# A change to a kernel

A Trainium2 kernel in raw Bass. Each change is traced through the code before it is run; then its result is given, and at the end why.

## The inputs

From the reference program:

~~~python
D_MODEL = 1024
BATCH = 1
SEQ = 1024
DEPTH = 1
DEC_BATCH = 8
DEC_SEQ = 1
PAST_LEN = 2048
PAGE_SIZE = 128
NSA_HEADS = 8
NSA_KV_HEADS = 2
NSA_GROUP = NSA_HEADS // NSA_KV_HEADS
HEAD_DIM = 64
ROPE_DIM = HEAD_DIM // 4
ROPE_THETA = 500000.0
CMP_BLOCK = 32
CMP_STRIDE = 16
SEL_BLOCK = 64
SEL_TOPN = 16
WINDOW = 512
Q_BLOCK = 128
FORCE_BONUS = 1000.0
N_NSA_ROWS = 4
DN_HEADS = 4
DN_HEAD_DIM = 128
DN_WIDTH = DN_HEADS * DN_HEAD_DIM
DN_CONV = 4
DN_CHUNK = 64
N_GROUPS = 4
EXPERTS_PER_GROUP = 8
N_EXPERTS = N_GROUPS * EXPERTS_PER_GROUP
TOP_K = 2
D_EXPERT = 512
MOE_BLOCK = 128
EPS = 1e-6
NSA_Q_COLS = NSA_HEADS * HEAD_DIM
NSA_KV_COLS = NSA_KV_HEADS * HEAD_DIM
SPLIT_SIZES = (NSA_Q_COLS,) + (NSA_KV_COLS,) * 6 + (NSA_HEADS * 3, 3 * DN_WIDTH, DN_HEADS, DN_HEADS, DN_WIDTH, D_MODEL, D_MODEL)
IN_COLS = sum(SPLIT_SIZES)
kernel_name = 'hybrid_nsa_gdn_hmoe_step'
~~~

The reference program's inputs, by name, type and shape:

~~~text
x_prompt: float32 [1, 1024, 1024]
x_sample: float32 [8, 1, 1024]
cache_nsa: float32 [1, 160, 128, 4, 2, 64]
page_table: int32 [8, 16]
state_win: float32 [1, 8, 512, 2, 2, 64]
state_dn_conv: float32 [1, 8, 3, 1536]
state_dn_S: float32 [1, 8, 4, 128, 128]
norm_mix: float32 [1, 1024]
w_in: float32 [1, 1024, 5408]
q_norm: float32 [1, 64]
k_norm: float32 [1, 3, 64]
cmp_pos: float32 [1, 2, 32, 64]
w_cmp: float32 [1, 2, 32, 64, 64]
dn_conv_w: float32 [1, 4, 1536]
dn_A_log: float32 [1, 4]
dn_dt_bias: float32 [1, 4]
dn_norm: float32 [1, 128]
w_proj_a: float32 [1, 512, 1024]
w_proj_b: float32 [1, 512, 1024]
w_out: float32 [1, 1024, 1024]
norm_ffn: float32 [1, 1024]
w_router_g: float32 [1, 1024, 4]
b_router_g: float32 [1, 4]
w_router_e: float32 [1, 1024, 32]
b_router_e: float32 [1, 32]
w_gate: float32 [1, 32, 1024, 512]
w_up: float32 [1, 32, 1024, 512]
w_down: float32 [1, 32, 512, 1024]
~~~

## The kernel

This version passes the check below. Parts that the changes do not touch are left out, as marked.

~~~python
from contextlib import ExitStack
import numpy as np
import concourse.bass as bass
from concourse import mybir
BF16 = mybir.dt.bfloat16
F32 = mybir.dt.float32
I32 = mybir.dt.int32
ALU = mybir.AluOpType
ACT = mybir.ActivationFunctionType
AX = mybir.AxisListType
P = 128
D = 1024
KD = D // P
TP = 1024
TS = 8
TT = TP + TS
NT = TP // P
# ... lines 18 to 21 left out
NH, NKV, HD = 8, 2, 64
ROT = 8
DH, DD = 4, 128
DW = DH * DD
NE, NG, EPG = 32, 4, 8
# ... lines 27 to 34 left out
MAXBLK = 53
# ... lines 36 to 39 left out
RAB, RZ, RW = 1304, 1312, 1824
def constants():
    cols, where, at = [], {}, 0
# ... lines 43 to 89 left out
CONST, WHERE = constants()
# ... lines 91 to 95 left out
    def at(self, name, offset, shape, dt=F32):
        self.n += 1
        return self.nc.alloc_sbuf_tensor_at(f"{name}_{self.n}", shape, dt, offset=offset)
# ... lines 99 to 110 left out
class Region:
    def __init__(self, L, start, end):
        self.L, self.start, self.end = L, start, end
    def __call__(self, name, shape, dt=F32):
        size = int(np.prod(shape[1:])) * (2 if dt == mybir.dt.bfloat16 else 4)
        r = self.L.at(name, self.start, shape, dt)
        self.start += (size + 31) // 32 * 32
        assert self.start <= self.end, (name, self.start, self.end)
        return r
BASE = 16512
A_HT = BASE
A_CONST = A_HT + KD * TT * 4
A_OB = A_CONST + ((CONST.shape[1] * 4 + 31) // 32) * 32
A_R = A_OB + DH * TT * 4
A_RS = A_R + NT * RW * 4
A_DN = A_RS + RW * 4
A_OA = A_DN + 12 * TT * 4
A_FREE = A_OA + DH * TT * 4
A_QT = A_DN
A_KT = A_QT + 4 * TT * 4
# ... lines 131 to 137 stand in the diff
class Steps:
    def __init__(self, engine, semaphore):
        self.engine, self.semaphore, self.n = engine, semaphore, 0
    def __call__(self, ins):
        self.n += 1
        ins.then_inc(self.semaphore, 1)
        self.engine.wait_ge(self.semaphore, self.n)
def block_project(nc, L, PS, C, constants_in, table, x_p, x_s, norm_gain, w_in, hT, R, Rs, dnT, state_conv, conv_w, A_log, dt_bias, q_norm, k_norm, state_win, ab_p, ab_s,
                  out_conv_p, out_conv_s, kv_p, kv_s, win_p, win_s):
    NC = 12
    NR = 4 + 3 * TS
    ctx = ExitStack()
    with ctx:
# ... lines 151 to 155 left out
        par_loaded, gain_loaded, act_step, dve_step, qsq_done, qss_done, mean_done, r_done, gain_ready, x_done, xg_done, rope_done, stored = map(
            sem, ("par_loaded", "gain_loaded", "act_step", "dve_step", "qsq", "qss", "mean", "r", "gain", "x", "xg", "rope", "stored"))
        x_loaded = [sem(f"x_loaded{i}") for i in range(4)]
# ... lines 159 to 161 left out
        N = Region(L, A_DN, A_OA)
        x4, junk, xn, rms, rs, ng = (N(n, [P] + d) for n, d in (("x", [4, D]), ("junk", [D]), ("xn", [2, D]), ("rms", [16]), ("rs", [16]), ("norm_gain", [KD])))
        sizes = [P] * NT + [TS]
        HEAD = WHERE["ones"][0]
        w = [L.at("w0", A_OB, [P, KD, 512]), L.at("w1", A_OA, [P, KD, 512])]
        wv = w_in.rearrange("(k p) n -> p k n", p=P)
        F = Region(L, A_FREE, A_END - 512)
# ... lines 169 to 173 left out
        gain = F("q_gain", [P, 3, HD])
# ... lines 175 to 179 left out
        tail = L.at("conv_tail", A_RS, [P, NC * P])[32:43, :]
# ... lines 181 to 184 left out
        for c, (pieces, at) in enumerate(loads):
            width = sum(b - a for a, b in pieces)
            first.append(len(units))
            if at is not None:
                for t in (range(NT + 1) if c < 6 else (NT, *range(NT))):
                    n = P if t < NT else TS
                    dst = R[:, t, at:at + width] if t < NT else Rs[0:TS, at:at + width]
                    if at == 0:
                        dst = dst.rearrange("p (j g d) -> p g j d", g=NKV, d=HD)
                    units.append((c, n, width, None, t, dst))
# ... lines 195 to 205 left out
        Z = 6
# ... lines 207 to 212 left out
        norm_at = {first[Z] + 3 + k: range(4 * k, 4 * k + 4) for k in range(6)}
# ... lines 214 to 219 left out
        def _(sp):
# ... lines 221 to 227 left out
            def tile(t):
                if t >= 4:
                    sp.wait_ge(xn_ready, t - 3)
                src = x_p[0, t * P:(t + 1) * P, :] if t < NT else x_s[:, 0, :]
                sp.dma_start(x4[0:sizes[t], t % 4, :], src).then_inc(x_loaded[t % 4], 16)
# ... lines 233 to 244 left out
            sp.dma_start(gain[:, 0, :], q_norm.unsqueeze(0).to_broadcast([P, HD])).then_inc(gain_loaded, 16)
            sp.dma_start(gain[:, 1, :], k_norm[0].unsqueeze(0).to_broadcast([P, HD])).then_inc(gain_loaded, 16)
            sp.dma_start(gain[:, 2, :], k_norm[1].unsqueeze(0).to_broadcast([P, HD])).then_inc(gain_loaded, 16)
# ... lines 248 to 261 left out
        def _(pe):
# ... lines 263 to 296 left out
            def turn(t):
# ... lines 298 to 301 left out
                for k in range(KD):
# ... lines 303 to 317 left out
            for i, (c, m_rows, n, m, t, _) in enumerate(units):
# ... lines 319 to 325 left out
                for k in range(KD):
# ... lines 327 to 334 left out
                    ins = nc.tensor.matmul(PS[i % 4][0:m_rows, 0:n], lhsT, rhs, start=(k == 0), stop=(k == KD - 1))
# ... lines 336 to 351 left out
        def _(act):
# ... lines 353 to 364 left out
            def square(t):
                n = sizes[t]
                act.wait_ge(x_loaded[t % 4], 16 * (t // 4 + 1))
# ... lines 368 to 372 left out
            for i, (c, m_rows, n, m, t, dst) in enumerate(units):
                act.wait_ge(mm_done, i + 1)
                s = PS[i % 4][0:m_rows, 0:n]
                if i in sample_units:
                    s, dst = PS[i % 4][:, 0:n], parts[:, 0:n]
# ... lines 378 to 381 left out
                nc.scalar.copy(dst, s).then_inc(act_copied, 1)
# ... lines 383 to 400 left out
        def _(pool):
            pool.wait_ge(head_loaded, 16)
            for t, n in enumerate(sizes):
                pool.wait_ge(squares_done, t + 1)
                pool.tensor_scalar(rms[0:n, t:t + 1], rms[0:n, t:t + 1], 1.0 / D, EPS, ALU.mult, ALU.add).then_inc(msq_done, 1)
# ... lines 406 to 421 left out
            for c, n, x in cases:
                pool.wait_ge(x_done, c + 1)
                for i, (at, h, slot) in enumerate(GROUPS):
                    ins = nc.gpsimd.tensor_tensor(heads(x, at, h), heads(x, at, h), gain[0:n, i:i + 1, :].to_broadcast([n, h, HD]), ALU.mult)
# ... lines 426 to 433 left out
        def _(dve):
# ... lines 435 to 532 left out
            nc.vector.tensor_scalar(gain[:, 0, :], gain[:, 0, :], HD ** -0.5, None, ALU.mult).then_inc(gain_ready, 1)
# ... lines 534 to 551 left out
def block_delta(nc, L, PS, C, dnT, ab, S_out):
    ctx = ExitStack()
    with ctx:
# ... lines 555 to 564 left out
        t, u = Region(L, A_OA, A_END - 512), Region(L, A_OB, A_R)
# ... lines 566 to 568 left out
        Wb, Bf, X = (t(n, C4) for n in ("W", "B_first", "X"))
# ... lines 570 to 901 left out
def block_delta_sample(nc, L, PS, C, state_S, dnT, ab_s, Os, S_out):
    ctx = ExitStack()
    with ctx:
# ... lines 905 to 909 left out
        t = Region(L, A_OA, A_OS)
# ... lines 911 to 988 left out
def block_gate_compress(nc, L, PS, C, dnT, Os, R, Rs, dn_norm, obT, gates_p, gates_s, qT, kT, cmp_pos, w_cmp, cpos, kv_cmp):
    ctx = ExitStack()
    with ctx:
        sem = L.signals.named("h_")
        gain_loaded, silu_done, zg_done, sq_done, ss_done, mean_done, r_done, y_done, y_tp_done, ob_copied, dve_step = map(
            sem, ("gain", "silu", "zg", "sq", "ss", "mean", "r", "y", "y_tp", "ob_copied", "dve_step"))
# ... lines 995 to 998 left out
        T = Region(L, A_FREE, A_OS)
        sq, y, gain = T("h_sq", [P, 2, DH, P]), T("h_y", [P, 2, DH, P]), T("h_gain", [P, P])
# ... lines 1001 to 1009 left out
        def _(sp):
# ... lines 1011 to 1016 left out
            sp.dma_start(gain[:, :], dn_norm.unsqueeze(0).to_broadcast([P, P])).then_inc(gain_loaded, 16)
# ... lines 1018 to 1032 left out
        def _(pool):
# ... lines 1034 to 1041 left out
            for c, n, o, z in tiles:
                pool.wait_ge(silu_done, c + 1)
                nc.gpsimd.tensor_tensor(z, z, gain[0:n, :].unsqueeze(1).to_broadcast([n, DH, P]), ALU.mult).then_inc(zg_done, 1)
# ... lines 1045 to 1131 left out
def load_pair_weights(nc, engine, w_cmp, W, loaded):
    for i in range(2):
        for t in range(2):
            for a in range(2):
                engine.dma_start(W[64 * t:64 * t + 64, i, :, a, :],
                                 w_cmp[i, 16 * a:16 * a + 16].rearrange("(q t) d e -> t d q e", t=2)[t]).then_inc(loaded, 16)
def block_cmp_norm(nc, L, PS, C, k_gain, n, B, kc, kcT, base, end, bank=0, values=None):
    ctx = ExitStack()
    with ctx:
        sem = L.signals.named(f"r{B}_")
        loaded, mean_done, r_done, k_ready, tp_done, copied, dve_step = map(sem, ("loaded", "mean", "r", "k_ready", "tp", "copied", "dve_step"))
        T = Region(L, base, end)
        gain = T("r_gain", [P, HD])
# ... lines 1145 to 1150 left out
        def _(sp):
            sp.dma_start(gain[:, :], k_gain.unsqueeze(0).to_broadcast([P, HD])).then_inc(loaded, 16)
# ... lines 1153 to 1163 left out
        def _(dve):
# ... lines 1165 to 1171 left out
            step(nc.vector.tensor_tensor(x, x, gain[0:n, :].unsqueeze(1).to_broadcast([n, 2 * B, HD]), ALU.mult))
# ... lines 1173 to 1191 left out
def block_attend_prompt(nc, L, PS, C, qT, kT, kcT, kv_cmp, R, gates, oaT):
# ... lines 1193 to 1195 left out
    with ctx:
# ... lines 1197 to 1199 left out
        T = Region(L, A_MID - 2 * TT * 4, A_OA)
        T2 = Region(L, A_FREE, A_SMALL)
# ... lines 1202 to 1229 left out
        def at(i, branch, k):
            return (CMP, SEL + k * P, WINB + (k - window(i)) * P)[branch]
# ... lines 1232 to 1255 left out
        def _(pe):
            def score(u, k):
# ... lines 1258 to 1260 left out
                for piece in seg[k]:
# ... lines 1262 to 1264 left out
                    for part in piece:
# ... lines 1266 to 1347 left out
        def _(dve):
            step = Steps(dve, dve_step)
            def maxima(u, k):
# ... lines 1351 to 1354 left out
                for piece in seg[k]:
                    dve.wait_ge(s_done, n + 1)
                    for part in piece:
# ... lines 1358 to 1421 left out
        def _(act):
            def exps(u, k):
# ... lines 1424 to 1430 left out
                for piece in seg[k]:
                    job = 3 * u + max((3, 1, 2)[part[0]] for part in piece)
# ... lines 1433 to 1435 left out
                    for part in piece:
# ... lines 1437 to 1453 left out
def load_keys(queue, cache, pages, stage, key_loaded, s):
    for p in range(HP):
        n = HP * s + p
        page = queue.value_load(pages[0:1, n:n + 1], min_val=0, max_val=cache.shape[0] - 1)
        queue.dma_start(stage[s % 3][:, p], cache[bass.ds(page, 1), :, 0:3 * P].rearrange("a t (i c) -> (a t) i c", c=P)).then_inc(key_loaded[s % 3], 16)
class Values:
    def __init__(self, nc, L, cache, pages):
# ... lines 1461 to 1464 left out
        self.tail = L.at("v_tail", A_SMALL - 1024, [P, 2, P])
        self.stage = [L.at(f"v_stage{i}", A_DN + 12288 * i, [P, n, P]) for i, n in enumerate((14, 24, 24))]
        self.pairs = L.at("v_pairs", A_R + 8192, [P, 32, P])
        self.weights = L.at("v_weights", A_R, [P, 16, P])
        homes = ((self.early, 0), (self.pairs, 16), (self.weights, 48), (self.tail, 64), (self.stage[1], 66), (self.stage[2], 90), (self.stage[0], 114))
        self.home = {first + i: tile[:, i, :] for tile, first in homes for i in range(tile.shape[1])}
    def load(self, queue, loaded, first, end):
        for n in range(first, end):
            page = queue.value_load(self.pages[0:1, n:n + 1], min_val=0, max_val=self.cache.shape[0] - 1)
            queue.dma_start(self.home[n], self.cache[bass.ds(page, 1), :, 3 * P:4 * P].rearrange("a t c -> (a t) c")).then_inc(loaded[n // 64], 16)
def block_window_keys(nc, L, PS, C, state_win, page_table, qT, kT, gates_s, qbd, snew, g64, pages, sw, cache, stage, key_loaded):
    ctx = ExitStack()
    with ctx:
# ... lines 1478 to 1480 left out
        kw = L.at("w_k", A_R, [P, TS, WIN // P, P])
        kwT = L.at("w_kT", A_R + 16384, [P, TS, WIN])
# ... lines 1483 to 1534 left out
def block_cache_keys(nc, L, PS, C, cache, pages, w_cmp, cpos, qbd, kcs, vcs, stage, key_loaded, values):
    ctx = ExitStack()
    with ctx:
# ... lines 1538 to 1540 left out
        X_ = Region(L, A_R, A_RS)
        W = X_("k_w", [P, 2, 8, 2, 64])
        T2 = [X_(f"k_T2{i}", [P, 2, 2, 8, P]) for i in range(2)]
        T3 = [X_(f"k_T3{i}", [P, PAST]) for i in range(2)]
        Y = Region(L, A_DN + 36864, A_OA - 2080)
# ... lines 1546 to 1589 left out
        def _(act):
            load_pair_weights(nc, act, w_cmp, W, w_loaded)
# ... lines 1592 to 1611 left out
        def _(pe):
# ... lines 1613 to 1623 left out
            def compress(b, c):
# ... lines 1625 to 1633 left out
                for q in range(8):
                    ins = nc.tensor.matmul(PS[6][:, c * P:(c + 1) * P], W[:, i, q, :, :].rearrange("p a e -> p (a e)"), T2[b % 2][:, i, g, q, :],
# ... lines 1636 to 1667 left out
def load_gate_weights(queue, w_in, q, wg, g_loaded):
    wv = w_in.rearrange("(k p) n -> p k n", p=P)
    for i, at in enumerate((MA0, MB0)):
        queue.dma_start(wg[q % 3][:, :, i, :], wv[:, :, at + 256 * q:at + 256 * q + 256]).then_inc(g_loaded[q % 3], 16)
def block_attend_sample(nc, L, PS, C, values, state_win, kcsT, vcs, qbd, snew, g64, sw, Rs, oaT, w_in, wg, g_loaded, w_a, wa, wa_loaded):
    ctx = ExitStack()
    with ctx:
# ... lines 1675 to 1680 left out
        X = Region(L, A_R + 40960, A_R + 49152)
        ss = L.at("b_ss", A_R + 49152, [64, PAST + 1])
        PT = L.at("b_PT", A_DN + 7168, [P, NPAGE, 64])
        wT = L.at("b_wT", A_DN + 11264, [P, WIN // P, 64])
        vw = L.at("b_vw", A_R + 24576, [P, TS, WIN // P, P])
# ... lines 1686 to 1692 left out
        def _(sp):
# ... lines 1694 to 1698 left out
            load_gate_weights(sp, w_in, 0, wg, g_loaded)
# ... lines 1700 to 1812 left out
def block_merge(nc, L, PS, C, w_in, w_b, w_out, hT, oaT, obT, mixed, wg, g_loaded, wa, wa_loaded, wo, wo_loaded):
    ctx = ExitStack()
    with ctx:
        sem = L.signals.named("x_")
        wb_loaded, mm_done, sig_done, t_done, m_done = map(sem, ("wb_loaded", "mm", "sig", "t", "m"))
        wb = L.at("x_wb", A_DN, [P, 4, D])
        T = Region(L, A_R + 32768, A_R + 41856)
        sg = [T(f"x_sig{i}", [P, 2, 512]) for i in range(2)]
        units = [(m, t0, n) for m in range(KD) for t0, n in THIRDS]
        block = ctx.enter_context(nc.Block())
        @block.sync
        def _(sp):
            sp.dma_start(wb[:, :, :], w_b.rearrange("(j p) n -> p j n", p=P)).then_inc(wb_loaded, 16)
            for q in range(1, 4):
                if q >= 3:
                    sp.wait_ge(mm_done, 6 * (q - 2))
                load_gate_weights(sp, w_in, q, wg, g_loaded)
            for i in range(2):
                sp.wait_ge(mm_done, 6 * (i + 2))
                sp.dma_start(wo[i][:, :, :], w_out[512 * i:512 * i + 512].rearrange("(k p) n -> p k n", p=P)).then_inc(wo_loaded, 16)
        @block.tensor
        def _(pe):
            for u, (m, t0, n) in enumerate(units):
# ... lines 1836 to 1841 left out
                for i in range(2):
                    for k in range(KD):
                        ins = nc.tensor.matmul(PS[b + i][:, 0:n], wg[q % 3][:, k, i, c:c + P], hT[:, k, t0:t0 + n], start=(k == 0), stop=(k == KD - 1))
# ... lines 1845 to 1857 left out
                    nc.scalar.activation(sg[u % 2][:, i, 0:n], PS[4 * (u % 2) + i][:, 0:n], ACT.Sigmoid).then_inc(sig_done, 1)
        @block.vector
        def _(dve):
            for u, (m, t0, n) in enumerate(units):
                for i in range(2):
                    dve.wait_ge(sig_done, 2 * u + i + 1)
                    nc.vector.tensor_tensor(sg[u % 2][:, i, 0:n], sg[u % 2][:, i, 0:n], PS[4 * (u % 2) + 2 + i][:, 0:n], ALU.mult).then_inc(t_done, 1)
        @block.gpsimd
        def _(pool):
# ... lines 1867 to 1873 stand in the diff
        small_loaded, scaled, zeroed, zero_stored, mm_done, x1_done, sq_done, mean_done, r_done, xn_done, h2_done, tp_done, x1T_done, lg_done, lg_copied, summed = map(
            sem, ("small", "scaled", "zeroed", "zero_stored", "mm", "x1", "sq", "mean", "r", "xn", "h2", "tp", "x1T", "lg", "lg_copied", "summed"))
        x_loaded = [sem("x_loaded0"), sem("x_loaded1")]
        h2_stored = [sem("h2_stored0"), sem("h2_stored1")]
        x1_stored = [sem(f"x1_stored{i}") for i in range(3)]
        Y = Region(L, A_HT, A_CONST)
        x = Y("o_x", [P, 2, D])
        junk = Y("o_junk", [P, D])
# ... lines 1882 to 1895 stand in the diff
        def store(sp, t):
            n = tiles[t][1]
            sp.wait_ge(h2_done, t + 1)
            sp.dma_start(h2_rows[t * P:t * P + n, :], h2p[0:n, t % 2, :]).then_inc(h2_stored[t % 2], 16)
        @block.sync
        def _(sp):
            for t, n in tiles:
                if t >= 2:
                    sp.wait_ge(x1_done, t - 1)
                src = x_p[0, t * P:(t + 1) * P, :] if t < NT else x_s[:, 0, :]
                sp.dma_start(x[0:n, t % 2, :], src).then_inc(x_loaded[t % 2], 16)
                if t == 0:
                    sp.dma_start(gain[:, :], norm_ffn.unsqueeze(0).to_broadcast([P, D])).then_inc(small_loaded, 16)
                    sp.dma_start(gk[:, :], norm_ffn.rearrange("(k p) -> p k", p=P), allow_slow_non_contiguous=True).then_inc(small_loaded, 16)
                    sp.dma_start(wr[:, :, 0:NG], w_rg.rearrange("(k p) n -> p k n", p=P)).then_inc(small_loaded, 16)
                    sp.dma_start(wr[:, :, NG:NG + NE], w_re.rearrange("(k p) n -> p k n", p=P)).then_inc(small_loaded, 16)
                    sp.dma_start(bias[:, 0:NG], b_rg.unsqueeze(0).to_broadcast([P, NG])).then_inc(small_loaded, 16)
# ... lines 1913 to 1918 stand in the diff
            sp.wait_ge(zeroed, 1)
            sp.dma_start(h2_rows[TT:TT + 1, :], zrow[:, :]).then_inc(zero_stored, 16)
            sp.wait_ge(zero_stored, 16)
        @block.tensor
        def _(pe):
            def project(t, n):
                if t >= 2:
                    pe.wait_ge(x1_done, t - 1)
                for half in range(2):
                    for k in range(KD):
                        ins = nc.tensor.matmul(PS[2 * (t % 2) + half][0:n, :], mixed[k][:, t * P:t * P + n], wo[k // 4][:, k % 4, 512 * half:512 * half + 512], start=(k == 0), stop=(k == KD - 1))
                ins.then_inc(mm_done, 1)
            pe.wait_ge(wo_loaded, 32)
            project(0, P)
            for t, n in tiles:
# ... lines 1934 to 1938 left out
                for k in range(KD):
                    ins = nc.tensor.transpose(PS[4 + k // 4][:, (k % 4) * P:(k % 4) * P + n], x1[0:n, t % 3, k * P:(k + 1) * P], C["ident"][0:n, 0:n])
# ... lines 1941 to 1946 left out
                for k in range(KD):
                    ins = nc.tensor.matmul(PS[6 + t % 2][0:n, 0:NG + NE], x1T[:, t % 2, k, 0:n], wr[:, k, :], start=(k == 0), stop=(k == KD - 1))
                ins.then_inc(lg_done, 1)
        @block.vector
        def _(dve):
            nc.vector.memset(zrow[:, :], 0.0).then_inc(zeroed, 1)
            nc.vector.memset(logits[:, NT, :], 0.0).then_inc(zeroed, 1)
            dve.wait_ge(zeroed, 2)
            def copy_logits(t, n):
                dve.wait_ge(lg_done, t + 1)
                nc.vector.scalar_tensor_tensor(logits[0:n, t, :], PS[6 + t % 2][0:n, 0:NG + NE], r[0:n, t:t + 1], bias[0:n, :], ALU.mult, ALU.add).then_inc(lg_copied, 1)
            dve.wait_ge(small_loaded, 96)
            nc.vector.tensor_tensor(wr[:, :, :], wr[:, :, :], gk[:, :].unsqueeze(2).to_broadcast([P, KD, NG + NE]), ALU.mult).then_inc(scaled, 1)
            for t, n in tiles:
                dve.wait_ge(mm_done, t + 1)
                dve.wait_ge(x_loaded[t % 2], 16 * (t // 2 + 1))
# ... lines 1963 to 1966 left out
                for half in range(2):
                    s = slice(512 * half, 512 * half + 512)
                    ins = nc.vector.tensor_tensor(x1[0:n, t % 3, s], PS[2 * (t % 2) + half][0:n, :], x[0:n, t % 2, s], ALU.add)
# ... lines 1970 to 1973 left out
                nc.vector.tensor_scalar(h2[0:n, t % 2, :], x1[0:n, t % 3, :], r[0:n, t:t + 1], None, ALU.mult).then_inc(xn_done, 1)
# ... lines 1975 to 1978 left out
        def _(act):
            for t, n in tiles:
# ... lines 1981 to 1983 left out
                nc.scalar.activation(junk[0:n, :], x1[0:n, t % 3, :], ACT.Square, accum_out=ss[0:n, t:t + 1]).then_inc(sq_done, 1)
                act.dma_start(y_p[t * P:(t + 1) * P, :] if t < NT else y_s, x1[0:n, t % 3, :]).then_inc(x1_stored[t % 3], 16)
# ... lines 1986 to 1992 left out
                act.wait_ge(s, 16 * 3)
        @block.gpsimd
        def _(pool):
            pool.wait_ge(small_loaded, 96)
            for t, n in tiles:
                pool.wait_ge(sq_done, t + 1)
                nc.gpsimd.tensor_scalar(mean[0:n, t:t + 1], ss[0:n, t:t + 1], 1.0 / D, EPS, ALU.mult, ALU.add).then_inc(mean_done, 1)
                pool.wait_ge(mean_done, t + 1)
                nc.gpsimd.tensor_tensor(r[0:n, t:t + 1], mean[0:n, t:t + 1], C["mhalf"][0:n, 0:1], ALU.pow).then_inc(r_done, 1)
# ... lines 2002 to 2022 stand in the diff
    ctx = ExitStack()
    with ctx:
# ... lines 2025 to 2031 stand in the diff
        mx, gi, den = N("mx", 1), N("gi", 1), N("den", 1)
        ga, gb = N("ga", NG), N("gb", NG)
        le, tmp, tmp2 = N("le", NE), N("tmp", NE), N("tmp2", NE)
        oh = [N("oh1", NE), N("oh2", NE)]
        m1, m2, ei = N("m1", 1), N("m2", 1), N("ei", 1)
        A = N("A", NE)
        before = Y("t_before", [P, NT1 + 1, NE])
        ex, w1 = N("ex", 1), N("w1", 1)
        count, over, end, end2, shift, eid128 = (Y("t_" + s, [P, NE]) for s in ("count", "over", "end", "end2", "shift", "eid128"))
# ... lines 2041 to 2045 left out
        Z = Region(L, A_OB + 4096, A_R)
        hot, eq, val = Z("t_hot", [P, 2 * NT1, SLOTS]), Z("t_eq", [P, 2 * NT1, MAXBLK]), Y("t_val", [P, 2 * NT1, 2, MAXBLK])
# ... lines 2048 to 2051 left out
        def _(dve):
# ... lines 2053 to 2125 left out
                ins.then_inc(hot_ready, 1)
            step(V.tensor_tensor(eb[:, :, :], cur[:, :].unsqueeze(1).to_broadcast([P, MAXOVER, NE]), C["blkid"][:, 0:MAXOVER].unsqueeze(2).to_broadcast([P, MAXOVER, NE]), ALU.is_le))
            step(V.tensor_reduce(ebs[:, :], eb[:, :, :], AX.X, ALU.add))
            V.tensor_scalar(blocks[0:1, NE:NE + MAXOVER], ebs[0:1, :], float(NE - 1), None, ALU.min)
            V.tensor_scalar(blocks[0:1, MAXBLK:MAXBLK + 1], cur[0:1, NE - 1:NE], float(NE), None, ALU.add)
            dve.wait_ge(table_done, 1)
            slot = slice(0, SLOTS)
            V.tensor_scalar(tokens[slot, 0:MAXBLK, 0], PS[3][slot, 0:MAXBLK], float(TT), None, ALU.add)
            step(V.tensor_scalar(far[slot, :], PS[3][slot, 0:MAXBLK], float(-TS), 4096.0, ALU.is_lt, ALU.mult))
            V.scalar_tensor_tensor(tokens[slot, 0:MAXBLK, 1], PS[3][slot, 0:MAXBLK], float(TS), far[slot, :], ALU.add, ALU.add)
# ... lines 2136 to 2144 stand in the diff
            nc.scalar.copy(iota[:, :], PS[2][:, 0:SLOTS]).then_inc(iota_ready, 1)
            act.wait_ge(exp_in, 1)
            nc.scalar.activation(ga[:, :, :], ga[:, :, :], ACT.Exp).then_inc(exp_done, 1)
            act.wait_ge(exp_in, 2)
            nc.scalar.activation(ex[:, :, :], ex[:, :, :], ACT.Exp).then_inc(exp_done, 1)
            act.wait_ge(weights_copied, 1)
            for j in range(3):
                nc.scalar.copy(slot_weight[SLOTS:P, :, j], slot_weight[32 * j:32 * j + 32, :, j])
        @block.tensor
        def _(pe):
# ... lines 2155 to 2157 left out
            nc.tensor.matmul(PS[0][:, 0:NE * NT1], C["strictT"], cols(A[:, :, :]), start=True, stop=False)
            nc.tensor.matmul(PS[0][:, 0:NE * NT1], C["ones"], cols(before[:, 0:NT1, :]), start=False, stop=True)
            nc.tensor.matmul(PS[1][:, 0:NE], C["ones"], before[:, NT1, :], start=True, stop=True).then_inc(rank_done, 1)
            for i in range(2 * NT1):
                n = P if i < 2 * NT else TS
                if i % (2 * NT1 // PARTS) == 0:
                    pe.wait_ge(hot_ready, i // (2 * NT1 // PARTS) + 1)
                ins = nc.tensor.matmul(PS[3][0:SLOTS, 0:2 * MAXBLK], hot[0:n, i, :], val[0:n, i, :, :].rearrange("p c b -> p (c b)"), start=(i == 0), stop=(i == 2 * NT1 - 1))
            ins.then_inc(table_done, 1)
def block_experts(nc, L, PS, C, weights, h2_rows, tokens, slot_weight, blocks, y_p, y_s):
# ... lines 2168 to 2174 stand in the diff
        T = Region(L, A_HT, A_CONST)
        x = [T(f"f_x{i}", [P, D]) for i in range(2)]
        xT = [T(f"f_xT{i}", [P, KD, SLOTS]) for i in range(2)]
        sg, a = T("f_sg", [P, 3, P]), T("f_a", [P, 3, P])
        aT = T("f_aT", [P, 3, P])
        out = [T(f"f_out{i}", [P, D]) for i in range(2)]
        gidx, sidx = (T(f"f_idx{i}", [P, 2, 2], I32) for i in range(2))
        NQ = 3 * P
        row = [slice(32 * t, 32 * t + 32) for t in range(4)]
        slot = slice(0, SLOTS)
        block = ctx.enter_context(nc.Block())
        def further(engine, each):
            n = engine.value_load(blocks[0:1, MAXBLK:MAXBLK + 1], min_val=NE, max_val=MAXBLK)
            with ExitStack() as open_tests:
                for b in range(NE, MAXBLK):
                    open_tests.enter_context(engine.If(n > b))
                    each(b)
        @block.sync
# ... lines 2193 to 2199 stand in the diff
                load(b, b % 3, b)
            def each(b):
                load(b, b % 3, sp.value_load(blocks[0:1, b:b + 1], min_val=0, max_val=NE - 1))
            further(sp, each)
        @block.gpsimd
        def _(pool):
            def gather(b):
                pool.indirect_dma_start(out=x[b % 2][slot, :], out_offset=None, in_=h2_rows,
                                        in_offset=bass.IndirectOffsetOnAxis(ap=tokens[slot, b, 0:1], axis=0),
                                        bounds_check=TT if b < 2 else TT - 1, oob_is_err=False).then_inc(x_loaded[b % 2], 16)
            def scatter(b):
                pool.wait_ge(out_act, b + 1)
                pool.wait_ge(out_dve, b + 1)
                if b >= 1:
                    pool.wait_ge(stored[1 - b % 2], 32 * ((b - 1) // 2 + 1))
                for c, y in enumerate((y_p, y_s)):
                    pool.indirect_dma_start(out=y, out_offset=bass.IndirectOffsetOnAxis(ap=tokens[slot, b, c:c + 1], axis=0), in_=out[b % 2][slot, :], in_offset=None,
                                            bounds_check=y.shape[0] - 1, oob_is_err=False, compute_op=ALU.add).then_inc(stored[b % 2], 16)
            gather(0)
            gather(1)
# ... lines 2220 to 2227 stand in the diff
            pool.wait_ge(x_loaded[1], 16 * (NE // 2 + 1))
            def each(b):
# ... lines 2230 to 2237 stand in the diff
            def transpose_rows(b, par, count):
                pe.wait_ge(x_loaded[par], 16 * count)
                if b >= 1:
                    pe.wait_ge(xT_act, b)
                    pe.wait_ge(xT_dve, b)
                for k in range(KD):
                    ins = nc.tensor.transpose(PS[k // 4][:, (k % 4) * SLOTS:(k % 4 + 1) * SLOTS], x[par][slot, k * P:(k + 1) * P], C["ident"][slot, slot])
                ins.then_inc(xt_done, 1)
            def gate_and_up(b, w, par, w_count):
                pe.wait_ge(xT_act, b + 1)
                pe.wait_ge(xT_dve, b + 1)
                pe.wait_ge(gu_loaded[w], 32 * w_count)
                for m, bank in ((wg[w], 2), (wu[w], 3)):
                    for k in range(KD):
                        for t in range(3):
                            nc.tensor.matmul(PS[bank][row[t], 0:NQ], xT[par][:, k, row[t]], m[:, k, 0:NQ], start=(k == 0), stop=(k == KD - 1))
                        for t in range(3):
                            ins = nc.tensor.matmul(PS[bank][row[3], P * t:P * t + P], xT[par][:, k, row[t]], m[:, k, NQ:FE], start=(k == 0 and t == 0), stop=(k == KD - 1 and t == 2))
# ... lines 2256 to 2261 left out
            def down(b, w, w_count):
                pe.wait_ge(aT_done, b + 1)
                pe.wait_ge(d_loaded[w], 16 * w_count)
                if b >= 1:
                    pe.wait_ge(out_act, b)
                    pe.wait_ge(out_dve, b)
                part = lambda t, k: aT[:, k, row[t]] if k < 3 else aT[:, t, row[3]]
                for k in range(4):
                    for t in range(3):
                        nc.tensor.matmul(PS[5][row[t], :], part(t, k), wd[w][:, k, 0:512], start=(k == 0), stop=(k == 3))
                    for t in range(2):
                        nc.tensor.matmul(PS[5][row[3], 256 * t:256 * t + 256], part(t, k), wd[w][:, k, 768:D], start=(k == 0 and t == 0), stop=(k == 3 and t == 1))
                for k in range(4):
                    for t in range(3):
                        nc.tensor.matmul(PS[6][row[t], 0:256], part(t, k), wd[w][:, k, 512:768], start=(k == 0), stop=(k == 3))
                    ins = nc.tensor.matmul(PS[6][row[3], 0:256], part(2, k), wd[w][:, k, 768:D], start=(k == 0), stop=(k == 3))
                ins.then_inc(down_done, 1)
            for b in range(2):
                transpose_rows(b, b, 1)
            for b in range(NE):
                gate_and_up(b, b % 3, b % 2, b // 3 + 1)
                if b >= 1:
                    down(b - 1, (b - 1) % 3, (b - 1) // 3 + 1)
                transposes(b)
                transpose_rows(b + 2, b % 2, b // 2 + 2)
            down(NE - 1, (NE - 1) % 3, (NE - 1) // 3 + 1)
# ... lines 2288 to 2295 stand in the diff
            def copy_rows(b, par):
                act.wait_ge(xt_done, b + 1)
                nc.scalar.copy(xT[par][:, 0:4, :], PS[0][:, 0:4 * SLOTS].rearrange("p (k n) -> p k n", k=4)).then_inc(xT_act, 1)
            def silu(b):
                act.wait_ge(gu_done, b + 1)
                nc.scalar.activation(sg[:, :, :], PS[2][:, 0:NQ].rearrange("p (j n) -> p j n", j=3), ACT.Silu).then_inc(silu_done, 1)
            def copy_out(b, par, count):
                act.wait_ge(down_done, b + 1)
                if b >= 2:
                    act.wait_ge(stored[par], 32 * count - 32)
                nc.scalar.copy(out[par][slot, 0:512], PS[5][slot, :])
                nc.scalar.copy(out[par][row[0], 768:D], PS[5][row[3], 0:256])
                nc.scalar.copy(out[par][row[1], 768:D], PS[5][row[3], 256:512]).then_inc(out_act, 1)
            for b in range(2):
                copy_rows(b, b)
            for b in range(NE):
                silu(b)
                if b >= 1:
                    copy_out(b - 1, (b - 1) % 2, (b - 1) // 2 + 1)
                copy_rows(b + 2, b % 2)
# ... lines 2316 to 2323 stand in the diff
            def copy_rows(b, par):
                dve.wait_ge(xt_done, b + 1)
                nc.vector.tensor_copy(xT[par][:, 4:8, :], PS[1][:, 0:4 * SLOTS].rearrange("p (k n) -> p k n", k=4)).then_inc(xT_dve, 1)
            def weighted(b, weight):
                dve.wait_ge(silu_done, b + 1)
                nc.vector.tensor_tensor(a[:, :, :], sg[:, :, :], PS[3][:, 0:NQ].rearrange("p (j n) -> p j n", j=3), ALU.mult).then_inc(prod_done, 1)
                dve.wait_ge(prod_done, b + 1)
                nc.vector.tensor_tensor(a[:, :, :], a[:, :, :], weight.to_broadcast([P, 3, P]), ALU.mult).then_inc(a_done, 1)
            def copy_out(b, par, count):
                dve.wait_ge(down_done, b + 1)
                if b >= 2:
                    dve.wait_ge(stored[par], 32 * count - 32)
                nc.vector.tensor_copy(out[par][slot, 512:768], PS[6][slot, 0:256])
                nc.vector.tensor_copy(out[par][row[2], 768:D], PS[6][row[3], 0:256]).then_inc(out_dve, 1)
            def copies(b):
                dve.wait_ge(at_done, b + 1)
                nc.vector.tensor_copy(aT[:, :, :], PS[4][:, 0:NQ].rearrange("p (j n) -> p j n", j=3)).then_inc(aT_done, 1)
            for b in range(2):
                copy_rows(b, b)
            for b in range(NE):
                weighted(b, slot_weight[:, b, :].unsqueeze(2))
                if b >= 1:
                    copy_out(b - 1, (b - 1) % 2, (b - 1) // 2 + 1)
                copies(b)
                copy_rows(b + 2, b % 2)
            copy_out(NE - 1, 1, NE // 2)
# ... lines 2350 to 2357 stand in the diff
    whole = nc.alloc_psum_tensor("psum", [P, 4096], F32)
    PS = [whole[:, 512 * i:512 * i + 512] for i in range(8)] + [whole[:, :]]
    table = L.at("constants", A_CONST, [P, CONST.shape[1]])
    C = {name: table[:, a:a + n] for name, (a, n) in WHERE.items()}
    hT = L.at("hT", A_HT, [P, KD, TT])
    R = L.at("R", A_R, [P, NT, RW])
    Rs = L.at("Rs", A_RS, [TS, RW])
    dnT = L.at("dnT", A_DN, [P, 12, TT])
    ab_p = L.at("ab_p", A_END - 512, [P, NT, 8])
    ab_s = L.at("ab_s", A_END - 256, [TS, 1, 8])
    rows = lambda ap: ap.rearrange("b t i g d -> b t (i g d)")
    block_project(nc, L, PS, C, I["shape_constants"], table, I["x_prompt"], I["x_sample"], I["norm_mix"][0], I["w_in"][0], hT, R, Rs, dnT, I["state_dn_conv"][0], I["dn_conv_w"][0], I["dn_A_log"][0], I["dn_dt_bias"][0],
                  I["q_norm"][0], I["k_norm"][0], rows(I["state_win"][0]), ab_p, ab_s, O["conv_prompt"][0, 0], O["conv_sample"][0],
                  rows(O["kv_prompt"][0])[0], rows(O["kv_sample"][0])[:, 0], rows(O["win_prompt"][0])[0], rows(O["win_sample"][0]))
    obT = L.at("obT", A_OB, [P, DH, TT])
    Os = L.at("Os", A_OS, [TS, DW])
    block_delta(nc, L, PS, C, dnT, ab_p, O["S_prompt"][0, 0])
    block_delta_sample(nc, L, PS, C, I["state_dn_S"][0], dnT, ab_s, Os, O["S_sample"][0])
    L.signals.renew()
    S = Region(L, A_SMALL, A_END)
# ... lines 2378 to 2381 left out
    block_gate_compress(nc, L, PS, C, dnT, Os, R, Rs, I["dn_norm"][0], obT, gates_p, gates_s, qT, kT, I["cmp_pos"][0], I["w_cmp"][0], cpos, kv_cmp)
    block_cmp_norm(nc, L, PS, C, I["k_norm"][0, 2], NCP, 1, kv_cmp[0:NCP, 0:1, :], kcT, A_FREE, A_SMALL)
    block_attend_prompt(nc, L, PS, C, qT, kT, kcT, kv_cmp, R, gates_p, oaT)
    L.signals.renew()
    Z = Region(L, A_FREE, A_SMALL)
    kcs, vcs, kcsT, qbd = Z("kcs", [P, TS, P]), Z("vcs", [P, TS, P]), Z("kcsT", [P, TS, P]), Z("qbd", [P, TS, 64])
    snew, g64 = Z("snew", [64, 2]), Z("g64", [64, 3])
    pages = Z("pages", [1, TS * NPAGE], I32)
    sw = L.at("sw", A_OA - 2080, [64, WIN + 1])
    wg = [L.at(f"x_wg{i}", at, [P, KD, 2, 256]) for i, at in enumerate((A_R, A_DN + 16384, A_DN + 32768))]
    wa = L.at("x_wa", A_R + 16384, [P, 4, D])
    wo = [L.at(f"o_w{i}", at, [P, 4, D]) for i, at in enumerate((A_DN + 16384, A_DN + 32768))]
    g_loaded = [nc.alloc_semaphore(f"g_loaded{i}") for i in range(3)]
    wa_loaded, wo_loaded = nc.alloc_semaphore("wa_loaded"), nc.alloc_semaphore("wo_loaded")
    cache = I["cache_nsa"][0].rearrange("n t i g d -> n t (i g d)")
# ... lines 2397 to 2399 left out
    block_window_keys(nc, L, PS, C, rows(I["state_win"][0]), I["page_table"], qT, kT, gates_s, qbd, snew, g64, pages, sw, cache, stage, key_loaded)
    block_cache_keys(nc, L, PS, C, cache, pages, I["w_cmp"][0], cpos, qbd, kcs, vcs, stage, key_loaded, values)
    block_cmp_norm(nc, L, PS, C, I["k_norm"][0, 2], NCS, TS, kcs[0:NCS, :, :], kcsT, A_R + 24576, A_R + 40960, 4, values)
    block_attend_sample(nc, L, PS, C, values, rows(I["state_win"][0]), kcsT, vcs, qbd, snew, g64, sw, Rs, oaT, I["w_in"][0], wg, g_loaded, I["w_proj_a"][0], wa, wa_loaded)
    L.signals.renew()
    lo, hi = L.at("mixed_lo", A_R + 41856, [P, 4, TT]), L.at("mixed_hi", A_FREE, [P, 4, TT])
    mixed = [(lo, hi)[m // 4][:, m % 4, :] for m in range(KD)]
    block_merge(nc, L, PS, C, I["w_in"][0], I["w_proj_b"][0], I["w_out"][0], hT, oaT, obT, mixed, wg, g_loaded, wa, wa_loaded, wo, wo_loaded)
    K = Region(L, A_OB, A_R)
    logits, tokens, weight, blocks = K("logits", [P, NT + 1, NG + NE]), K("tokens", [P, MAXBLK + 2, 2], I32), K("weight", [P, NT + 1, 2]), K("blocks", [1, 64], I32)
# ... lines 2410 to 2418 stand in the diff
        "norm_mix", "w_in", "q_norm", "k_norm", "cmp_pos", "w_cmp", "dn_conv_w", "dn_A_log", "dn_dt_bias", "dn_norm",
        "w_proj_a", "w_proj_b", "w_out", "norm_ffn", "w_router_g", "b_router_g", "w_router_e", "b_router_e",
        "w_gate", "w_up", "w_down"]
_OUTS = [("y_prompt", (1, TP, D)), ("y_sample", (TS, 1, D)), ("kv_prompt", (1, 1, TP, 4, NKV, HD)), ("kv_sample", (1, TS, 1, 4, NKV, HD)),
         ("win_prompt", (1, 1, WIN, 2, NKV, HD)), ("win_sample", (1, TS, WIN, 2, NKV, HD)),
         ("conv_prompt", (1, 1, 3, 3 * DW)), ("conv_sample", (1, TS, 3, 3 * DW)),
         ("S_prompt", (1, 1, DH, DD, DD)), ("S_sample", (1, TS, DH, DD, DD))]
def kernel(**inputs):
    import concourse.bacc as bacc
# ... lines 2428 to 2436 left out
~~~

## The check

Each version is built for the chip and then run in the instruction-level simulator with its race detector on. The run must end, and the outputs must be finite and agree with the reference within bounds. A version can fail by a data race, a semaphore race, a deadlock, NaN or inf, wrong values, a read of memory that it has not written, or a refusal by the build. The simulator fills memory that was never written with NaN and refuses most reads of bytes that still belong to an earlier tile. The race detector takes semaphore waits and drains, with what follows from them, as order. Queue order serves between TensorE's matmuls and transposes, except in the row-tile case below; on another engine it does not order a compute instruction's write after an earlier compute instruction's read, whatever the distance. It also counts as data races, when nothing orders them, two engines on one PSUM bank and 32-partition quadrant, reads included; two matmuls from different row tiles of one tiling mode into one bank and quadrant; and two Pool instructions in which different Q7 cores both read or both write the same 16 partitions, the cores being counted from each operand's start partition. A wait on an engine's compute instruction covers its earlier compute instructions. Most reads of SBUF or PSUM bytes last written under another tensor's name are refused, padding included.

## Change 1, to the kernel above

~~~diff
--- before.py
+++ after.py
@@ -131,7 +131,7 @@
 A_MID = A_KT + 4 * TT * 4
 A_END = 229344
 THIRDS = [(TT // 3 * i, TT // 3) for i in range(3)]
-A_W = A_R + (NT + 1) * D * 4
+A_PIECE = A_R + 128
 A_SMALL = A_END - 4096
 A_OS = A_SMALL - 2048
 GROUPS = ((Q0, 8, 0), (KS0, 2, 8), (KW0, 2, 10))
@@ -1867,7 +1867,7 @@
             for u, (m, t0, n) in enumerate(units):
                 pool.wait_ge(t_done, 2 * u + 2)
                 nc.gpsimd.tensor_tensor(mixed[m][:, t0:t0 + n], sg[u % 2][:, 0, 0:n], sg[u % 2][:, 1, 0:n], ALU.add).then_inc(m_done, 1)
-def block_out(nc, L, PS, C, x_p, x_s, norm_ffn, w_rg, w_re, b_rg, b_re, mixed, wo, wo_loaded, h2_rows, logits, y_p, y_s):
+def block_out(nc, L, PS, C, weights, x_p, x_s, norm_ffn, w_rg, w_re, b_rg, b_re, mixed, wo, wo_loaded, h2_rows, logits, y_p, y_s):
     ctx = ExitStack()
     with ctx:
         sem = L.signals.named("o_")
@@ -1882,14 +1882,15 @@
         h2 = Y("o_h2", [P, 2, D])
         x1T = Y("o_x1T", [P, 2, KD, P])
         gain = Y("o_gain", [P, D])
-        Z = Region(L, A_R, A_R + 32768)
-        x1 = Z("o_x1", [P, 3, D])
+        load_gate, load_up, load_down = weights[5:]
+        x1 = L.at("o_x1", A_OB + 4096, [P, 3, D])
+        h2p = L.at("o_h2p", A_PIECE + 32768, [P, 2, D])
+        Z = Region(L, A_RS, A_PIECE + 65536)
+        zrow = Z("o_zero", [1, D])
         wr = Z("o_wr", [P, KD, NG + NE])
         gk = Z("o_gk", [P, KD])
         bias = Z("o_bias", [P, NG + NE])
-        h2p = Z("o_h2p", [P, 2, D])
-        by_row = lambda x: x.rearrange("p (k j r) -> p k r j", k=KD // 2, r=2)
-        zrow = Z("o_zero", [1, D])
+        by_row = lambda x: x.rearrange("p (j k) -> p k j", k=KD)
         ss, mean, r = Z("o_ss", [P, 16]), Z("o_mean", [P, 16]), Z("o_r", [P, 16])
         tiles = [(t, P) for t in range(NT)] + [(NT, TS)]
         block = ctx.enter_context(nc.Block())
@@ -1913,6 +1914,8 @@
                     sp.dma_start(bias[:, NG:NG + NE], b_re.unsqueeze(0).to_broadcast([P, NE])).then_inc(small_loaded, 16)
                 if t >= 1:
                     store(sp, t - 1)
+                if t in (2, 3, 4, 5):
+                    (load_gate, load_up, load_down, load_gate)[t - 2](sp, t // 5, t // 5)
             store(sp, NT)
             sp.wait_ge(h2_stored[0], 16 * 5)
             sp.wait_ge(h2_stored[1], 16 * 4)
@@ -2002,21 +2005,24 @@
                 pool.wait_ge(xn_done, t + 1)
                 if t >= 2:
                     pool.wait_ge(h2_stored[t % 2], 16 * (t // 2))
-                nc.gpsimd.tensor_tensor(h2p[0:n, t % 2, :].rearrange("p (k r j) -> p k r j", k=KD // 2, r=2), by_row(h2[0:n, t % 2, :]), by_row(gain[0:n, :]),
+                nc.gpsimd.tensor_tensor(h2p[0:n, t % 2, :].rearrange("p (k j) -> p k j", k=KD), by_row(h2[0:n, t % 2, :]), by_row(gain[0:n, :]),
                                         ALU.mult).then_inc(h2_done, 1)
 def expert_weights(L, w_gate, w_up, w_down):
     sem = L.signals.named("f_")
     gu_loaded, d_loaded = ([sem(n + str(i)) for i in range(3)] for n in ("gu_loaded", "d_loaded"))
-    W = [L.at(f"f_W{i}", A_R + 49152 * i, [P, 3 * 4096]) for i in range(3)]
-    wg, wu = ([w[:, o:o + 4096].rearrange("p (k n) -> p k n", k=KD) for w in W] for o in (0, 4096))
-    wd = [w[:, 8192:12288].rearrange("p (k n) -> p k n", k=4) for w in W]
+    piece = lambda name, i, k: L.at(f"f_{name}", A_PIECE + 16384 * i, [P, k, 4096 // k])
+    wg, wu = ([piece(name, i, KD) for i in at] for name, at in (("wg", (0, 7, 5)), ("wu", (1, 2, 6))))
+    wd = [piece("wd", i, 4) for i in (4, 3, 8)]
     of = lambda w, e: w[bass.ds(e, 1)]
-    def load_gate_and_up(queue, i, e):
-        for dst, w in ((wg[i], w_gate), (wu[i], w_up)):
-            queue.dma_start(dst.rearrange("p (k r) n -> p k (r n)", r=2), of(w.rearrange("e (k p r) n -> e p k (r n)", p=P, r=2), e).rearrange("a p k n -> (a p) k n")).then_inc(gu_loaded[i], 16)
+    def load_rows(queue, dst, w, i, e):
+        queue.dma_start(dst[i][:, :, :], of(w.rearrange("e (p k) n -> e p k n", p=P), e).rearrange("a p k n -> (a p) k n")).then_inc(gu_loaded[i], 16)
+    def load_gate(queue, i, e):
+        load_rows(queue, wg, w_gate, i, e)
+    def load_up(queue, i, e):
+        load_rows(queue, wu, w_up, i, e)
     def load_down(queue, i, e):
-        queue.dma_start(wd[i], of(w_down.rearrange("e (k p) n -> e p k n", p=P), e).rearrange("a p k n -> (a p) k n")).then_inc(d_loaded[i], 16)
-    return wg, wu, wd, gu_loaded, d_loaded, load_gate_and_up, load_down
+        queue.dma_start(wd[i][:, :, :], of(w_down.rearrange("e (k p) n -> e p k n", p=P), e).rearrange("a p k n -> (a p) k n")).then_inc(d_loaded[i], 16)
+    return wg, wu, wd, gu_loaded, d_loaded, load_gate, load_up, load_down
 def block_route(nc, L, PS, C, logits, weight, tokens, slot_weight, blocks, weights):
     NT1 = NT + 1
     PARTS = 3
@@ -2025,7 +2031,7 @@
         sem = L.signals.named("t_")
         step_sem, exp_in, exp_done, a_ready, rank_done, iota_done, iota_ready, hot_ready, table_done, weights_copied = map(
             sem, ("step", "exp_in", "exp", "a_ready", "rank", "iota", "iota_ready", "hot_ready", "table", "weights_copied"))
-        load_gate_and_up, load_down = weights[5:]
+        load_gate, load_up, load_down = weights[5:]
         Y = Region(L, A_HT, A_CONST)
         g, e = logits[:, :, 0:NG], logits[:, :, NG:NG + NE]
         N = lambda name, n: Y("t_" + name, [P, NT1, n])
@@ -2136,9 +2142,11 @@
             V.tensor_copy(slot_weight[slot, :, :], PS[3][slot, MAXBLK:2 * MAXBLK].unsqueeze(2).to_broadcast([SLOTS, MAXBLK, 3])).then_inc(weights_copied, 1)
         @block.sync
         def _(sp):
-            for e in range(3):
-                load_gate_and_up(sp, e, e)
-                load_down(sp, e, e)
+            load_up(sp, 1, 1)
+            load_down(sp, 1, 1)
+            load_gate(sp, 2, 2)
+            load_up(sp, 2, 2)
+            load_down(sp, 2, 2)
         @block.scalar
         def _(act):
             act.wait_ge(iota_done, 1)
@@ -2168,7 +2176,7 @@
     ctx = ExitStack()
     with ctx:
         sem = L.signals.named("f_")
-        wg, wu, wd, gu_loaded, d_loaded, load_gate_and_up, load_down = weights
+        wg, wu, wd, gu_loaded, d_loaded, load_gate, load_up, load_down = weights
         xt_done, xT_act, xT_dve, gu_done, silu_done, prod_done, a_done, at_done, aT_done, down_done, out_act, out_dve, gidx_ready, sidx_ready, scattered = map(
             sem, ("xt", "xT_act", "xT_dve", "gu", "silu", "prod", "a", "at", "aT", "down", "out_act", "out_dve", "gidx", "sidx", "scattered"))
         x_loaded, stored = ([sem(n + str(i)) for i in range(2)] for n in ("x_loaded", "stored"))
@@ -2193,7 +2201,8 @@
         def _(sp):
             def load(b, w, e):
                 sp.wait_ge(gu_done, b - 2)
-                load_gate_and_up(sp, w, e)
+                load_gate(sp, w, e)
+                load_up(sp, w, e)
                 sp.wait_ge(down_done, b - 2)
                 load_down(sp, w, e)
             for b in range(3, NE):
@@ -2220,8 +2229,9 @@
             for b in range(NE):
                 pool.wait_ge(xt_done, b + 1)
                 gather(b + 2)
-                if b >= 1:
-                    scatter(b - 1)
+                if b >= 2:
+                    scatter(b - 2)
+            scatter(NE - 2)
             scatter(NE - 1)
             pool.wait_ge(stored[1], 32 * (NE // 2))
             pool.wait_ge(x_loaded[0], 16 * (NE // 2 + 1))
@@ -2230,8 +2240,8 @@
                 pool.wait_ge(xt_done, b + 1)
                 gather(b + 2)
                 scatter(b)
+                pool.wait_ge(x_loaded[b % 2], 16 * (b // 2 + 2))
                 pool.wait_ge(stored[b % 2], 32 * (b // 2 + 1))
-                pool.wait_ge(x_loaded[b % 2], 16 * (b // 2 + 2))
             further(pool, each)
         @block.tensor
         def _(pe):
@@ -2288,8 +2298,8 @@
             def each(b):
                 gate_and_up(b, b % 3, b % 2, b // 3 + 1)
                 transposes(b)
+                down(b, b % 3, b // 3 + 1)
                 transpose_rows(b + 2, b % 2, b // 2 + 2)
-                down(b, b % 3, b // 3 + 1)
             further(pe, each)
         @block.scalar
         def _(act):
@@ -2316,8 +2326,8 @@
             copy_out(NE - 1, 1, NE // 2)
             def each(b):
                 silu(b)
+                copy_out(b, b % 2, b // 2 + 1)
                 copy_rows(b + 2, b % 2)
-                copy_out(b, b % 2, b // 2 + 1)
             further(act, each)
         @block.vector
         def _(dve):
@@ -2350,8 +2360,8 @@
             def each(b):
                 weighted(b, slot_weight[:, b, :].unsqueeze(2))
                 copies(b)
+                copy_out(b, b % 2, b // 2 + 1)
                 copy_rows(b + 2, b % 2)
-                copy_out(b, b % 2, b // 2 + 1)
             further(dve, each)
 def build(nc, I, O):
     L = Layout(nc)
@@ -2410,9 +2420,9 @@
     slot_weight = K("slot_weight", [P, MAXBLK, 3])
     assert K.start <= A_OB + 4096
     h2_rows = nc.dram_tensor("h2_rows", [TT + 1, D], F32, kind="Internal").ap()
-    block_out(nc, L, PS, C, I["x_prompt"], I["x_sample"], I["norm_ffn"][0], I["w_router_g"][0], I["w_router_e"][0],
+    weights = expert_weights(L, I["w_gate"][0], I["w_up"][0], I["w_down"][0])
+    block_out(nc, L, PS, C, weights, I["x_prompt"], I["x_sample"], I["norm_ffn"][0], I["w_router_g"][0], I["w_router_e"][0],
               I["b_router_g"][0], I["b_router_e"][0], mixed, wo, wo_loaded, h2_rows, logits, O["y_prompt"][0], O["y_sample"][:, 0])
-    weights = expert_weights(L, I["w_gate"][0], I["w_up"][0], I["w_down"][0])
     block_route(nc, L, PS, C, logits, weight, tokens, slot_weight, blocks, weights)
     block_experts(nc, L, PS, C, weights, h2_rows, tokens, slot_weight, blocks, O["y_prompt"][0], O["y_sample"][:, 0])
 _INS = ["x_prompt", "x_sample", "cache_nsa", "page_table", "state_win", "state_dn_conv", "state_dn_S",
~~~

### Trace

**Step 1. The hunks, in order.**
- `A_W` goes. `A_PIECE = A_R + 128` comes.
- `block_out` takes `weights`.
- `o_x1` moves to `A_OB + 4096`, `o_h2p` to `A_PIECE + 32768`, and the small tiles to `Region(L, A_RS, A_PIECE + 65536)`. `by_row` becomes a three-dim view.
- SP issues four expert loads at t = 2 to 5.
- Pool's product writes `"p (k j)"`.
- `expert_weights` makes nine tensors of 16384 bytes, uses a `(p k)` row order, and has three load functions.
- `block_route` loads the other five pieces.
- `block_experts` unpacks eight values, and SP's `load` calls gate then up.
- Scatters lag by two. `each` is reordered on Pool, PE, ACT and DVE.
- `expert_weights` is called before `block_out`.

**Step 2. Address map, relative to A_R.** TT = 1032. A_RS = 8·1824·4 = 58368; A_DN = +7296 = 65664; A_OA = +49536 = 115200; A_FREE = +16512 = 131712. Piece i starts at 128 + 16384·i:
- 0: 128..16512
- 1: 16512..32896
- 2: 32896..49280
- 3: 49280..65664
- 4: 65664..82048
- 5: 82048..98432
- 6: 98432..114816
- 7: 114816..131200
- 8: 131200..147584

`mixed_hi` already reaches 131712 + 16512 = 148224, so the end lies within used space.

**Step 3. Do the early loads hit live bytes in `block_out`?** `(load_gate, load_up, load_down, load_gate)[t - 2](sp, t // 5, t // 5)` gives wg[0] (piece 0), wu[0] (piece 1), wd[0] (piece 4) and, with 5 // 5 = 1, wg[1] (piece 7). Live in the block are `mixed_lo` 41856..58368, `mixed_hi` 131712..148224, `wo` 82048..114816, `h2p` 32896..41088 and Z from 58368. None meets pieces 0, 1, 4 or 7; `wo[1]` ends at 114816 exactly where piece 7 begins. The earlier tenants (`x_wg0`, `x_wa`, `x_wb`, `oaT`) are last read by PE in `block_merge`, one `nc.Block` earlier. The end of that Block already has to order Pool's `mixed` writes before PE's reads here, since no printed semaphore does.

**Step 4. The moved tiles.** `x1` takes A_OB+4096..A_OB+16384, below A_R = A_OB+16512. Below it the K tiles take 1296 + 448 + 96 + 256 + 640 = 2736 bytes, under 4096. `obT` is last used in the merge. Z holds zrow 4096, wr 1152, gk 32, bias 160 and three of 64: 5632 of 7296, starting where `mixed_lo` ends. `h2p` ends at 41088, short of 41856. All are written under their new names before being read: x1 by DVE, h2p by Pool, wr, gk and bias by DMA, zrow by memset.

**Step 5. Do `block_route`'s loads and tiles overwrite something pending?** Pieces 2, 3, 5, 6 and 8 cover h2p, mixed, Z and wo. SP ends `block_out` with `h2_stored[0]` at 80 (five stores), `h2_stored[1]` at 64 (four) and `zero_stored` at 16. ACT ends with `act.wait_ge(s, 16 * 3)`, so the stores out of x1 have landed before `t_hot` and `t_eq` are written over it. Route's other tiles lie in A_HT..A_CONST, so pieces 0, 1, 4 and 7 stay intact.

**Step 6. Load counts.** gu_loaded[0] gets 16 + 16 in `block_out`; gu_loaded[1] gets one in each block; gu_loaded[2] gets both in route. Each reaches 32 for `pe.wait_ge(gu_loaded[w], 32 * w_count)`. d_loaded reaches 16 each. At b = 3 SP waits gu_done ≥ 1 before overwriting wg[0] and wu[0], and down_done ≥ 1 before wd[0]. The DMA semaphore waits are for full counts, which the Trainium skill's DMA page says is what landed data needs. `weights[5:]` yields three functions, and the eight-way unpack matches. No `renew()` is printed between the early call and the experts.

**Step 7. Does the contraction order still match?** Weights: `"e (p k) n -> e p k n"` puts row 8p + k at [p, k]. h2p: out column k·128 + j receives h2 column 8j + k, through `"p (j k) -> p k j"` on h2 and gain alike. PE transposes `x[..., k*P:(k+1)*P]`, so xT[p, k] is feature 8p + k. Sample: p = 3, k = 5 is feature 29 on both sides. `w_down` keeps `(k p)`. The router uses x1 with `(k p)` in wr, untouched. Shapes n×8×128 agree on all three operands, and all are SBUF on Pool.

**Step 8. The delayed scatters.** Trip 0: wait xt_done 1, gather 2, no scatter. Trip 2: gather 4, scatter 0. Trip 31: gather 33, scatter 29; then 30 and 31. Could it deadlock? `copy_out(b-1)` in ACT trip b needs scatter(b-3), issued in Pool trip b-1 after xt_done ≥ b. That comes from `transpose_rows(b-1)` in PE trip b-3. Scatter(b-3) needs copy_out(b-3), in ACT trip b-2. Everything points backwards. `transpose_rows(b+2)` in PE trip b needs gather(b+2), which sits behind scatter(b-3), whose down is in PE trip b-2: also backwards.

Final counts: stored[1] = 16·32 = 512 as awaited; x_loaded[0] has 17 gathers (0..32) = 272 as awaited. Buffer `out[par]` is rewritten only after `stored[par] >= 32*count-32`, so the longer lag leaves its contents safe.

**Step 9. The reordered `each`.** Take b = 32.
- PE: gate_and_up, transposes, down(32), transpose_rows(34).
- ACT: silu, copy_out(32), copy_rows(34).
- DVE: weighted, copies, copy_out(32), copy_rows(34).
- Pool: gather(34) after xt_done ≥ 33, then scatter(32).

down needs aT_done 33 (copies, earlier on DVE) and out_act/out_dve 32. copy_out needs stored[0] ≥ 512, scatter(30), awaited before. transpose_rows(34) needs xT_act/xT_dve 34, met by copy_rows(33) in the fixed loop, and gather(34), which precedes scatter on Pool. No cycle appears.

xT[0] is rewritten after xt_done ≥ 35, a PE increment later than gate_and_up(32), so that read is covered. The aT rewrite in trip 33 follows at_done 34, behind down(32) on PE. Pool's swapped waits ask 288 (18 gathers) and 544 (17 scatters); their order does not matter as both must hold.

**Step 10. Unseen lines.** The body of `transposes`, the signals class and any use of the removed `A_W` in omitted lines are not shown; no printed line uses `A_W`.

**Step 11. Weighing.** No fault was found. The riskiest new access is wg[1] into piece 7 during `block_out`, squeezed between wo[1] and mixed_hi; 114816..131200 against 114816 and 131712 closes it. The feature permutation is the other place for a silent error, and step 7 matches it index by index. The version is expected to pass.

Verdict before the run: it passes the check (chance of passing: 90 in 100).

### Result

The version passed the check. It also gave the right result on a Trainium2 chip.

## Why change 1 passed

A near version read memory that it had not written, or went out of bounds:

~~~text
RuntimeError: Attempt to read data for sbuf tensor mixed_hi_172_16028 (id: 177) accessed memory that's potentially conflicting with
  - o_wr_198_16935 (line 98, 
~~~

From that version to this one:

~~~diff
--- before.py
+++ after.py
@@ -1886,6 +1886,6 @@
         x1 = L.at("o_x1", A_OB + 4096, [P, 3, D])
         h2p = L.at("o_h2p", A_PIECE + 32768, [P, 2, D])
-        zrow = L.at("o_zero", A_RS, [1, D])
-        Z = Region(L, A_PIECE + 147456, A_SMALL)
+        Z = Region(L, A_RS, A_PIECE + 65536)
+        zrow = Z("o_zero", [1, D])
         wr = Z("o_wr", [P, KD, NG + NE])
         gk = Z("o_gk", [P, KD])
~~~

The deciding place is the new home of `block_out`'s small tiles. In that block `mixed` is still being read, and four expert pieces are loading. `Z = Region(L, A_RS, A_PIECE + 65536)` runs from A_R+58368, where `mixed_lo` ends (41856 + 16512), to at most A_R+65664, where piece 4 begins, the destination of the early `load_down`. The tiles need 5632 of its 7296 bytes.

The near version instead used `Region(L, A_PIECE + 147456, A_SMALL)`, with only `o_zero` at A_RS. That region starts at A_R+147584, the end of piece 8. `mixed_hi` starts at A_FREE = A_R+131712 and ends at A_R+148224. The first tile, `o_wr`, 1152 bytes, therefore covered the last 640 bytes of `mixed_hi`: columns 872 to 1031 of its last plane. SP loads `wr` at t == 0, while `project` still reads `mixed`, hence a read of `mixed_hi` in conflict with `o_wr`. The first such read is likely tile 6 (columns 768 to 895); the printed message does not say.

The deciding rule is the check's own: most reads of bytes last written under another tensor's name are refused, and the message shows that this read of `mixed_hi` was. On a chip the router weights would replace part of `mixed_hi` (not run).

The trace in hindsight. The forecast was right. Step 4 decided it: Z starts "where `mixed_lo` ends" and uses 5632 of 7296 bytes, with step 2's map giving piece 4 at 65664.

Step 4 has one false count: "1296 + 448 + 96 + 256 + 640 = 2736". `Region` rounds 1296 up to 1312, so the sum is 2752, still under 4096.

Step 11 names wg[1] in piece 7 as riskiest; its bounds 114816 and 131200 are right, but the near version broke at Z, against `mixed_hi`'s end.

Step 3's Block-end order was inferred, not shown by a printed line. Its list of earlier tenants is also incomplete: piece 1 ends at 32896 and so covers the first 128 bytes of `x_sig0` (from A_R+32768), which Pool, not PE, reads last in `block_merge`; the same Block end has to cover it. Step 10's left-out lines (`transposes`, signals) stayed unseen; the pass settles both for the simulator, and the chip result was right.

To carry over. When small tiles are moved between buffers placed by fixed offsets, compute the start and end of every buffer still to be read, and of every early load, against the new region; the end of the last weight piece need not be the end of live data.
